# A change to a kernel

A Trainium2 kernel in Tile. Each change is traced through the code before it is run; then its result is given, and at the end why.

## The inputs

From the reference program:

~~~python
D_MODEL = 1024
BATCH = 1
SEQ = 1024
DEPTH = 2
GRID_W = 64
CTX_LEN = 256
EPS = 1e-6
ROPE_THETA = 10000.0
F32 = jnp.float32
A_HEADS = 4
A_QK_DIM = 64
A_V_DIM = 2 * A_QK_DIM
A_WIDTH = A_HEADS * A_V_DIM
A_PROJ = 2 * (A_HEADS * 2 * A_QK_DIM) + A_WIDTH
Q_BLOCK = 128
B_HEADS = 8
B_HEAD = 64
B_WIDTH = B_HEADS * B_HEAD
B_DECAY_LORA = 64
B_AAA_LORA = 64
B_GATE_LORA = 128
B_GN_EPS = 64e-5
B_PROJ = 3 * B_WIDTH + B_DECAY_LORA + B_AAA_LORA + B_GATE_LORA
C_HEADS = 8
C_HEAD = 64
C_WIDTH = C_HEADS * C_HEAD
C_GROUPS = 2
C_REP = C_HEADS // C_GROUPS
C_STATE = 128
C_CONV = 5
C_CHUNK = 128
C_CONV_DIM = C_WIDTH + 2 * C_GROUPS * C_STATE
C_PROJ = C_WIDTH + C_CONV_DIM + 2 * C_HEADS
D_HEADS = 4
D_KEY = 64
D_VAL = 128
D_WIDTH = D_HEADS * D_VAL
D_GATE_LORA = 16
D_GATE_TAU = 16.0
D_CHUNK = 64
D_PROJ = 2 * D_HEADS * D_KEY + 2 * D_WIDTH + D_GATE_LORA
MLP_HIDDEN = 4 * D_MODEL
EVEN_IN = A_PROJ + B_PROJ
ODD_IN = C_PROJ + D_PROJ
MIX_WIDTH = A_WIDTH + B_WIDTH
~~~

The reference program's inputs, by name, type and shape:

~~~text
x: float32 [1, 1024, 1024]
c: float32 [1, 1024]
ctx: float32 [1, 256, 1024]
c_ctx: float32 [1024]
l0_mod_w: float32 [1024, 6144]
l0_mod_b: float32 [6144]
l0_norm1: float32 [1024]
l0_norm2: float32 [1024]
l0_w_in: float32 [1024, 3328]
l0_w_out: float32 [1024, 1024]
l0_mlp_w1: float32 [1024, 4096]
l0_mlp_w2: float32 [4096, 1024]
l0_lam_q1: float32 [64]
l0_lam_k1: float32 [64]
l0_lam_q2: float32 [64]
l0_lam_k2: float32 [64]
l0_subln: float32 [128]
l0_mu: float32 [1792]
l0_w0_f: float32 [512]
l0_w2_f: float32 [64, 512]
l0_w0_b: float32 [512]
l0_w2_b: float32 [64, 512]
l0_a0: float32 [512]
l0_a2: float32 [64, 512]
l0_g2: float32 [128, 512]
l0_k_k: float32 [512]
l0_k_a: float32 [512]
l0_r_k: float32 [512]
l0_lnx_w: float32 [512]
l0_lnx_b: float32 [512]
l1_mod_w: float32 [1024, 6144]
l1_mod_b: float32 [6144]
l1_norm1: float32 [1024]
l1_norm2: float32 [1024]
l1_w_in: float32 [1024, 3104]
l1_w_out: float32 [1024, 1024]
l1_mlp_w1: float32 [1024, 4096]
l1_mlp_w2: float32 [4096, 1024]
l1_conv_w: float32 [5, 1024]
l1_conv_b: float32 [1024]
l1_dt_bias_f: float32 [8]
l1_a_log_f: float32 [8]
l1_dt_bias_b: float32 [8]
l1_a_log_b: float32 [8]
l1_d_skip: float32 [8]
l1_ssm_norm: float32 [512]
l1_gk_up_f: float32 [16, 256]
l1_gk_b_f: float32 [256]
l1_gk_up_b: float32 [16, 256]
l1_gk_b_b: float32 [256]
l1_gla_norm: float32 [128]
final_norm: float32 [1024]
~~~

## The kernel

This version passes the check below. Parts that the changes do not touch are left out, as marked.

~~~python
import math
from contextlib import ExitStack, contextmanager
from itertools import chain
import numpy as np
import concourse.bass as bass
import concourse.tile as tile
from concourse import mybir
F32 = mybir.dt.float32
F32R = mybir.dt.float32r
I32 = mybir.dt.int32
AF = mybir.ActivationFunctionType
ALU = mybir.AluOpType
AX = mybir.AxisListType
P = 128
NCTX = 256
NLAT = 1024
NT = NCTX + NLAT
ALL_GROUPS = ((0, 256), (256, 512), (768, 512))
LAT_GROUPS = ((256, 512), (768, 512))
END_GROUPS = ((256, 512), (0, 256), (768, 256))
# ... lines 21 to 23 left out
class Net:
    def __init__(self, es, tc, ins):
        self.es, self.tc, self.nc, self.ins = es, tc, tc.nc, ins
        pool = lambda name, bufs=1, **k: es.enter_context(tc.tile_pool(name=name, bufs=bufs, **k))
        self.const = pool("const")
        self.frame(NCTX, NT)
        self.dram = pool("dram", 1, space=DRAM)
        self.nq, self.ps = 0, None
        self.nw = (3, 3)
        self.nadat, self.nsq, self.pool_adds = 2, 4, False
        self.mod_tag = "si"
# ... lines 35 to 37 left out
    def pools(self, **kw):
        with ExitStack() as es:
            for k, b in kw.items():
                setattr(self, k, es.enter_context(self.tc.tile_pool(name=k, bufs=b)))
            yield
    def banks(self, turn, **kw):
        if self.ps:
            self.ps.__exit__(None, None, None)
        self.ps = self.tc.tile_pool(name="ps", bufs=1, space=PSUM)
        self.bank = self.ps.__enter__()
        self.nb, self.turn = kw, turn
# ... lines 49 to 53 left out
        whi = self.wp.tile([P, w], F32R, name="whi", tag="whi", bufs=self.nw[1])
        wlo = self.wp.tile([P, w], F32R, name="wlo", tag="wlo", bufs=self.nw[1])
        self.split(whi, wlo, raw, "a", "g")
        return whi, wlo
    def psum(self, n=512, tag=None):
        if tag is None:
            tag = self.turn[self.nq % len(self.turn)]
            self.nq += 1
        return self.bank.tile([P, n], F32, name=tag, tag=tag, bufs=self.nb[tag])
    def mm3(self, out, pairs, start=True, stop=True):
        n = len(pairs)
        for i, ((lh, ll), (rh, rl)) in enumerate(pairs):
            self.nc.tensor.matmul(out, lh, rh, start=start and i == 0, stop=False)
            self.nc.tensor.matmul(out, lh, rl, start=False, stop=False)
            self.nc.tensor.matmul(out, ll, rh, start=False, stop=stop and i == n - 1)
# ... lines 69 to 90 left out
        for _ in range(iters):
# ... lines 92 to 138 left out
    def mods(self, pool, bufs, modw, modb, which, names):
# ... lines 140 to 144 left out
    def mod_gain(self, g, scale, name):
        out = self.const.tile([P, 8, 2], F32, name=name)
        self.nc.vector.scalar_tensor_tensor(out=out, in0=scale, scalar=1.0, in1=g.unsqueeze(2).to_broadcast([P, 8, 2]),
                                            op0=ALU.add, op1=ALU.mult)
        return out
    def rms_rows(self, pool, xs, g0, gn, eps=1e-6):
        nc = self.nc
        s = slice(g0, g0 + gn)
        nb = gn // P
# ... lines 154 to 170 left out
        rs = self.rsqrt_small(pool, ssq, nb, 1.0 / 1024, eps, f"n{nb}")
# ... lines 172 to 178 left out
    def ada(self, pool, xs, gain, shift, groups, save=None, ready=False):
# ... lines 180 to 184 left out
        def fill(q):
# ... lines 186 to 190 left out
            for i, (x, (h, l)) in enumerate(zip(xs, out)):
# ... lines 192 to 207 left out
                for part, src in enumerate((h, l) if save is not None else ()):
                    nc.sync.dma_start(out=save[i, part][:, s], in_=src[:, s].bitcast(F32))
        fill.rms = rms
        return out, fill
    def normalize(self, pool, xs, groups):
        for g0, gn in groups:
            rows = self.rms_rows(pool, xs, g0, gn)
            for x in xs:
                self.nc.vector.tensor_tensor(out=x[:, g0 : g0 + gn], in0=x[:, g0 : g0 + gn], in1=rows, op=ALU.mult)
    def projs(self, ws, h, groups, evicts):
# ... lines 218 to 234 stand in the diff
        for g0, gn in groups:
            ps = self.psum(gn, tag)
            self.mm3(ps, [((whi[:, k * P : k * P + P], wlo[:, k * P : k * P + P]),
                           (h[k][0][:, g0 : g0 + gn], h[k][1][:, g0 : g0 + gn])) for k in range(n)])
            evict(ps, g0, gn)
    def mlp(self, pool, xs, h, w1, w2, gate, groups, aside=iter(()), after=None, wide=None):
        nc = self.nc
        NH = 32
        wide = wide or groups
        hid = {}
        def tile(j):
            w = self.wload(w1[j])
            hh = pool.tile([P, self.nt], F32R, name="hidh", tag="hidh", bufs=3)
            hl = pool.tile([P, self.nt], F32R, name="hidl", tag="hidl", bufs=3)
            def evict(ps, g0, gn):
                r = pool.tile([P, 512], F32, name="relu", tag="relu", bufs=1)[:, :gn]
                nc.scalar.activation(out=r, in_=ps, func=AF.Relu)
                nc.gpsimd.tensor_tensor(out=r, in0=r, in1=r, op=ALU.mult)
                self.split(hh[:, g0 : g0 + gn], hl[:, g0 : g0 + gn], r, eng_lo="v")
            hid[j] = (hh, hl)
            return w, evict
        def up(j):
            w, evict = tile(j)
            self.proj(w, h, wide, evict)
            next(aside, None)
        def down(c):
            ws = [self.wload(w2[j]) for j in (2 * c, 2 * c + 1)]
            hs = [hid.pop(2 * c), hid.pop(2 * c + 1)]
# ... lines 263 to 287 left out
class Rwkv:
    HC = 0.5 * math.exp(-0.5)
    def __init__(self, net, k):
        self.n, self.nc, self.k = net, net.nc, k
        d = net.dram
        self.kr = [d.tile([10, P, 2, 4, P], F32, name=f"rw_kr{i}") for i in range(2)]
        self.bk = [d.tile([P, 4, 20, 2, 64], F32, name=f"rw_bk{i}") for i in range(2)]
# ... lines 295 to 300 left out
    def shifted(self, pool, w, h, j, tag):
# ... lines 302 to 306 left out
        def evict(ps, g0, gn):
            o = g0 + (1 if g0 < NCTX else 3)
            nc.scalar.copy(out=t[:, o : o + gn], in_=ps)
            nc.scalar.activation(out=u[:, g0 : g0 + gn], in_=ps, func=AF.Copy, scale=k["om"][:, j : j + 1])
# ... lines 311 to 316 left out
    def lora(self, pool, wd_ad, gd):
        nc = self.nc
        tw = wd_ad[0:64, :]
        sg = pool.tile([P, NT], F32, name="rw_sg", tag="rw_sg", bufs=1)
        nc.scalar.activation(out=tw, in_=tw, func=AF.Tanh)
        nc.scalar.activation(out=sg, in_=gd, func=AF.Tanh, scale=0.5)
        nc.vector.tensor_scalar(out=sg, in0=sg, scalar1=0.5, scalar2=0.5, op0=ALU.mult, op1=ALU.add)
        return tw, wd_ad, sg
# ... lines 325 to 331 stand in the diff
        for g0, gn in ALL_GROUPS:
            ps = n.psum(gn)
            nc.tensor.matmul(ps, a2[64:128, cols], wd_ad[64:128, g0 : g0 + gn], start=True, stop=True)
            nc.scalar.activation(out=a[:, g0 : g0 + gn], in_=ps, func=AF.Tanh, scale=0.5, bias=one("ha0"))
        nc.scalar.activation(out=a, in_=a, func=AF.Copy, scale=0.5, bias=0.5)
        kk = pool.tile([P, NT], F32, name="rw_kk", tag="rw_kk", bufs=1)
        nc.scalar.activation(out=kk, in_=kf, func=AF.Copy, scale=one("k_k"))
        sq = tmp("rw_sq")
        nc.scalar.activation(out=sq, in_=kk, func=AF.Square)
# ... lines 341 to 346 left out
        for g0, gn in ALL_GROUPS:
# ... lines 348 to 361 left out
        for g0, gn in ALL_GROUPS:
# ... lines 363 to 367 left out
        for g0, gn in ALL_GROUPS:
# ... lines 369 to 372 left out
        for d in range(2):
# ... lines 374 to 379 left out
            for b0 in (0, 4, 8):
                nb = min(4, 10 - b0)
# ... lines 382 to 388 left out
        for d, (w2, hw0) in enumerate(((w2f, "hw0f"), (w2b, "hw0b"))):
# ... lines 390 to 409 left out
            for src, e, eng, to in ((kk, E[:, :, 0:64], nc.vector, 0), (kka, Ei, nc.gpsimd, (0, 1)),
# ... lines 411 to 415 left out
                if eng is nc.vector:
                    nc.sync.dma_start(out=self.kr[d][:, :, to, i].rearrange("w p t -> p w t"), in_=t.rearrange("p (w t) -> p w t", t=P))
                    continue
                for rows, slot in zip((slice(0, 64), slice(64, P)), to):
                    nc.sync.dma_start(out=self.bk[d][rows, i, :, slot], in_=chunks(t)[rows])
    def start(self, pool):
        self.pool = pool
        self.S = pool.tile([P, 2, 4, 64], F32, name="S", tag="S", bufs=2)
        self.nc.vector.memset(self.S, 0.0)
# ... lines 425 to 449 stand in the diff
                    for hh in range(2):
                        rows = slice(64 * hh, 64 * hh + 64)
                        nc.tensor.matmul(ps[hh][:, i * P : i * P + P], bk[d][rows, i, c], kr[d][rows, :, i, tok], start=True, stop=True)
# ... lines 453 to 474 stand in the diff
        for c in range(2):
            ps = n.psum(512, "rw")
            for d in range(2):
                sa, sb = o["sc"][d, c]
                for i in range(4):
                    cc = slice(i * 64, i * 64 + 64)
# ... lines 481 to 509 stand in the diff
            odd = lambda t: t.rearrange("p u (b h t) -> p u b h t", h=2, t=half)[:, :, :, 1]
            tt, wt = T([P, NU, 32], "itt"), T([P, NU, 32], "iwt")
            nc.vector.transpose(out=tt, in_=v)
            ps = n.psum(512, "rw")
            for q in range(NU):
# ... lines 515 to 530 stand in the diff
        for r in dn:
            nc.gpsimd.tensor_copy(out=u[r, :, 32:64], in_=v[r])
        ps = n.psum(512, "rw")
# ... lines 534 to 540 stand in the diff
                nc.vector.tensor_scalar(out=wt[dn[hh]], in0=src, scalar1=-1.0, scalar2=None, op0=ALU.mult)
            else:
                nc.scalar.activation(out=wt[dn[hh]], in_=src, func=AF.Copy, scale=-1.0)
        ps = n.psum(512, "rw")
# ... lines 545 to 558 stand in the diff
        last = sw == 9 and c == 1
        tok = slice(c * 64, c * 64 + 64)
        units = [(d, i, hh, rows) for d in range(2) for i in range(4) for hh, rows in enumerate((A, B))]
        part = lambda t, d, i: t[:, (4 * d + i) * 64 : (4 * d + i) * 64 + 64]
        kr, sav, S = o["kr"], o["sav"][c], self.S
# ... lines 564 to 576 stand in the diff
        cc = lambda i: slice(i * 64, i * 64 + 64)
        if not last:
# ... lines 579 to 585 stand in the diff
            nc.vector.tensor_tensor(out=s8(Sn), in0=s8(Sn), in1=self.end[:, 2 * sw + c, :].unsqueeze(2).to_broadcast([P, 8, 64]), op=ALU.mult)
            self.S = Sn
        ps = n.psum(512, "rw")
        for q, (d, i, hh, rows) in enumerate(units):
            nc.tensor.matmul(part(ps, d, i)[rows], S[rows, d, i], kr[d][rows, 1, i, tok], start=q < 2, stop=False)
        for q, (d, i, hh, rows) in enumerate(units):
# ... lines 592 to 622 stand in the diff
        load = lambda src: self.loaded(pool, src)
        flat = lambda t: t.rearrange("p i t -> p (i t)")
        t, bv, g = load(self.yd[w]), load(self.bv[:, :, s].rearrange("i p t -> p i t")), load(self.g[:, :, s].rearrange("i p t -> p i t"))
        yc = pool.tile([P, 4, P], F32, name="po_y", tag="po_y", bufs=PY)
        way = lambda x, back: x[:, :, ::-1] if back else x
        nc.gpsimd.tensor_tensor(out=yc, in0=way(y, d == 1), in1=way(t, d == 0), op=ALU.add)
        ps = n.psum(512, tag)
# ... lines 630 to 636 left out
        ps = n.psum(512, tag)
# ... lines 638 to 648 left out
        for part, t in enumerate((hi, lo)):
# ... lines 650 to 656 left out
class Attn:
    def __init__(self, net, k):
        self.n, self.nc, self.k = net, net.nc, k
        d = net.dram
        mk = lambda nm: [[d.tile([P, NT], F32, name=f"at_{nm}{h}{s}") for s in "hl"] for h in range(4)]
# ... lines 662 to 703 stand in the diff
        lo = pool.tile([P, 512], F32R, name="at_lo", tag="at_lo", bufs=1)[:, :gn]
# ... lines 705 to 713 stand in the diff
            for b in range(gn // P):
                nc.tensor.transpose(ps[:, b * P : b * P + P], t[:, b * P : b * P + P], n.ident)
# ... lines 716 to 722 stand in the diff
        l4 = lamv.rearrange("p (a b) -> p a b", b=2)
        nc.vector.tensor_tensor(out=pr, in0=l4[:, :, 0], in1=l4[:, :, 1], op=ALU.mult)
        ps = n.psum(2)
        for m in range(2):
            nc.tensor.matmul(ps[:, m : m + 1], pr[:, m : m + 1].to_broadcast([P, P]), n.ones, start=True, stop=True)
        e = pool.tile([P, 2], F32, name="lam_e")
        nc.scalar.activation(out=e, in_=ps, func=AF.Exp)
        nl = pool.tile([P, 1], F32, name="lam_n")
        nc.vector.tensor_tensor(out=nl, in0=e[:, 1:2], in1=e[:, 0:1], op=ALU.subtract)
        nc.vector.tensor_scalar(out=nl, in0=nl, scalar1=-(0.8 - 0.6 * math.exp(0.0)), scalar2=None, op0=ALU.add)
# ... lines 733 to 739 stand in the diff
                if qp == 0:
                    kv = self.load(hd)
                o = self.queries(hd, qp)
                for b in range(2):
# ... lines 744 to 753 stand in the diff
    def tile(self, nm, dt=F32R, w=NT, bufs=1):
        return self.pool.tile([P, w], dt, name=nm, tag=nm, bufs=bufs)
    def load(self, hd):
        n, nc, tl = self.n, self.nc, self.tile
        K = []
        for m in range(2):
            k = tl(f"ak{m}")
            for half in range(2):
                nc.sync.dma_start(out=k[64 * half : 64 * half + 64].bitcast(F32), in_=self.kk[hd][half][64 * m : 64 * m + 64])
# ... lines 763 to 765 left out
        self.rz = self.pool.tile([P, 10], F32, name="a_rz", tag="a_rz", bufs=2)
        return K, v
    def queries(self, hd, qp):
# ... lines 769 to 771 left out
        for m in range(2):
            qh, ql = tl(f"aqh{m}", F32R, 256, 2), tl(f"aql{m}", F32R, 256, 2)
            for half in range(2):
                nc.sync.dma_start(out=qh[64 * half : 64 * half + 64].bitcast(F32),
                                  in_=self.q[hd][0][64 * m : 64 * m + 64, qp * 256 : qp * 256 + 256])
                nc.sync.dma_start(out=ql[64 * half : 64 * half + 64].bitcast(F32),
                                  in_=self.q[hd][1][64 * m : 64 * m + 64, qp * 256 : qp * 256 + 256])
            QS.append((qh, ql))
        return dict(q=QS, nk=256 if qp == 0 else NT, mx=tiny("a_mx"), z=tiny("a_z"), r=tiny("a_r"), e={}, rz=self.rz, part=slice(2 * qp, 2 * qp + 2))
    def scores(self, o, K, b, m):
# ... lines 782 to 813 stand in the diff
            if k2 < nb:
                ps = n.psum(512, "mm")
                for kk in range(2):
                    c = slice(k2 * 256 + kk * P, k2 * 256 + kk * P + P)
                    for b in range(2):
                        nc.tensor.transpose(ps[:, kk * 256 + b * P : kk * 256 + b * P + P], es[b, 0][:, c], n.ident)
                ws.append(tl("a_w", F32, 512, 3))
# ... lines 821 to 836 left out
        rs = n.rsqrt_small(self.pool, ms, 10, 1.0 / 128, 1e-5, "at")
        nc.vector.tensor_tensor(out=rs, in0=rs, in1=rz, op=ALU.mult)
        for g0, gn in ALL_GROUPS:
# ... lines 840 to 850 left out
class Ssd:
    def __init__(self, net, k):
# ... lines 853 to 857 left out
        self.bt = d.tile([10, P, 256], F32, name="ss_bt")
# ... lines 859 to 861 left out
    def conv_in(self, pool, j):
# ... lines 863 to 866 left out
        def evict(ps, g0, gn):
            o = g0 + (2 if g0 < NCTX else 6)
            nc.scalar.copy(out=t[:, o : o + gn], in_=ps)
        return t, evict
    def conv(self, pool, t, j, ctx):
        nc, k = self.nc, self.k
        f = pool.tile([P, NT], F32, name="cv_f", tag="cv_f", bufs=2)
        for o, s, m in ((0, 0, 256), (260, 256, 1024))[1 - ctx :]:
            dst = f[:, s : s + m]
# ... lines 876 to 882 left out
    def by_token(self, pool, f, dst):
        n, nc = self.n, self.nc
        for b0 in range(0, 10, 4):
            nb = min(4, 10 - b0)
# ... lines 887 to 892 left out
    def feature(self, pool, t, j):
        nc = self.nc
        f = self.conv(pool, t, j, j < 6)
        dst, i = ((self.xf, j) if j < 4 else (self.bf, j - 4) if j < 6 else (self.cf, j - 6))
# ... lines 897 to 899 left out
    def gate(self, pool, w, h, j):
        nc = self.nc
        def evict(ps, g0, gn):
            z = pool.tile([P, 512], F32, name="zg", tag="zg", bufs=3)[:, :gn]
            nc.scalar.activation(out=z, in_=ps, func=AF.Silu)
            nc.sync.dma_start(out=self.z[j][:, g0 - NCTX : g0 - NCTX + gn], in_=z)
# ... lines 906 to 918 left out
        ps = n.psum(320, "sp")
# ... lines 920 to 927 left out
        ps = n.psum(480, "sp")
        for s, nm in enumerate(("upto", "from", "all")):
# ... lines 930 to 941 left out
    def scan(self, pool, ypool):
        n, nc = self.n, self.nc
        self.pool = pool
        T = self.tile
# ... lines 946 to 977 left out
    def tile(self, shape, nm, bufs=1):
        return self.pool.tile(shape, F32, name=nm, tag=nm, bufs=bufs)
    def intra(self, w):
        n, nc, k, T = self.n, self.nc, self.k, self.tile
# ... lines 982 to 1006 left out
                nc.tensor.matmul(pd, k["after" if d == 0 else "before"], rl.rearrange("p h t -> p (h t)"), start=d == 0, stop=d == 1)
# ... lines 1008 to 1012 left out
        py = n.psum(512, "mm")
# ... lines 1014 to 1027 left out
        n, nc, k, T = self.n, self.nc, self.k, self.tile
# ... lines 1029 to 1031 left out
        pe, py = n.psum(512, "sp"), n.psum(512, "mm")
# ... lines 1033 to 1044 left out
        n, nc, k, T = self.n, self.nc, self.k, self.tile
# ... lines 1046 to 1056 left out
        rs = n.rsqrt_small(self.pool, ss, 2, 1.0 / 256, 1e-6, "ss")
# ... lines 1058 to 1065 left out
class Gla:
# ... lines 1067 to 1085 left out
    def values(self, pool, w, h, j):
        n, nc = self.n, self.nc
        def evict(ps, g0, gn):
            t = pool.tile([P, 512], F32, name="zg", tag="zg", bufs=3)[:, :gn]
            nc.scalar.copy(out=t, in_=ps)
            vt = pool.tile([P, 4, P], F32, name="gf_vt", tag="gf_vt", bufs=2)[:, : gn // P]
            ps = n.psum(gn, "ss")
            for b in range(gn // P):
                nc.tensor.transpose(ps[:, b * P : b * P + P], t[:, b * P : b * P + P], n.ident)
            nc.scalar.copy(out=vt, in_=ps.rearrange("p (w f) -> p w f", f=P))
            nc.sync.dma_start(out=self.vt[g0 : g0 + gn, j, :].rearrange("(w p) f -> p w f", p=P), in_=vt)
        n.proj(w, h, ALL_GROUPS, evict)
    def gate(self, pool, w, h, j):
        n, nc = self.n, self.nc
        def evict(ps, g0, gn):
            t = pool.tile([P, 512], F32, name="zg", tag="zg", bufs=3)[:, :gn]
            nc.scalar.activation(out=t, in_=ps, func=AF.Silu)
            nc.sync.dma_start(out=self.g[j][:, g0 - NCTX : g0 - NCTX + gn], in_=t)
# ... lines 1104 to 1106 left out
        self.L = {}
# ... lines 1108 to 1200 left out
    def scan(self, pool, keep):
        n, nc = self.n, self.nc
        T = lambda shape, nm, bufs=1: pool.tile(shape, F32, name=nm, tag=nm, bufs=bufs)
        self.y = [keep.tile([P, NLAT], F32, name="gy", tag="g5" if h < 2 else "g4", bufs=6 if h < 2 else 2) for h in range(4)]
        S = []
# ... lines 1206 to 1210 left out
        R = (slice(0, 64), slice(64, 128))
# ... lines 1212 to 1250 left out
    def post(self, pool, o):
        n, nc, k = self.n, self.nc, self.k
        for h in range(4):
            for s in (slice(0, 512), slice(512, 1024)):
                g = pool.tile([P, 512], F32, name="gp_g", tag="gp_g", bufs=2)
                sq = pool.tile([P, 512], F32, name="gp_sq", tag="gp_sq", bufs=1)
                nc.sync.dma_start(out=g, in_=self.g[h][:, s])
                y = self.y[h][:, s]
                nc.scalar.activation(out=sq, in_=y, func=AF.Square)
                ss = n.psum(4, "si")
                for b in range(4):
                    nc.tensor.matmul(ss[:, b : b + 1], sq[:, b * P : b * P + P], n.ones, start=True, stop=True)
                rs = n.rsqrt_small(pool, ss, 4, 1.0 / 128, 1e-6, "gl")
                bc = n.psum(512, "si")
                for b in range(4):
                    nc.tensor.matmul(bc[:, b * P : b * P + P], rs[:, b : b + 1].to_broadcast([P, P]), n.ident, start=True, stop=True)
                nc.vector.scalar_tensor_tensor(out=y, in0=y, scalar=k["gla_norm"], in1=bc, op0=ALU.mult, op1=ALU.mult)
                nc.vector.tensor_tensor(out=y, in0=y, in1=g, op=ALU.mult)
                n.split(o[h][0][:, s], o[h][1][:, s], y, "a")
                yield
# ... lines 1271 to 1283 left out
def masks():
    p=np.arange(128); s=p%64; t=np.arange(64)
    S,T_=s[:,None],t[None,:]
# ... lines 1287 to 1317 left out
ODD={}
# ... lines 1319 to 1327 left out
def pack_inputs(inp):
# ... lines 1329 to 1371 left out
    for l, m in enumerate(ms):
# ... lines 1373 to 1375 left out
CUTS = (0, 256, 384, 1152, 1280)
PL = 3
# ... lines 1378 to 1395 stand in the diff
        nc = n.nc
        dma = nc.sync.dma_start
        n.consts(I["ident"], I["sel"])
        k0, k1 = {}, {}
        def packed(pool, k, nm):
            t = pool.tile([P, I[nm].shape[1]], F32, name="t_" + nm)
            dma(out=t, in_=I[nm])
            k.update({s: t[:, a:b] for s, (a, b) in off[nm].items()})
# ... lines 1404 to 1407 left out
        L = lambda name: tc.tile_pool(name=name, bufs=1)
        R = lambda name: tc.tile_pool(name=name, bufs=1, side="right")
        usual = lambda: n.banks(("sp", "ss"), mm=3, sp=2, si=1, ss=2)
        usual()
        es.callback(lambda: n.ps.__exit__(None, None, None))
        def load_x(pool, src, groups):
            a = groups[0][0]
            xs = [pool.tile([P, n.nt], F32, name=f"x{i}") for i in range(8)]
# ... lines 1416 to 1418 left out
        def finish(steps):
            for _ in steps:
                pass
        def mix_steps(xs, w, k0, o, gate, groups, ms=range(8), tags=None):
            for m in ms:
                def evict(ps, g0, gn, m=m):
                    xg = xs[m][:, g0 : g0 + gn]
                    j = 1 if g0 < n.nctx else 0
                    nc.vector.scalar_tensor_tensor(out=xg, in0=ps, scalar=gate[:, m, j : j + 1], in1=xg, op0=ALU.mult, op1=ALU.add)
# ... lines 1428 to 1431 left out
        mix_out = lambda *a, **k: finish(mix_steps(*a, **k))
# ... lines 1433 to 1437 left out
        small = lambda nm, w: n.const.tile([P, w], F32, name=nm)
        for d, s in (("hw0f", "w0_f"), ("hw0b", "w0_b"), ("ha0", "a0"), ("hm", "mu")):
            k0[d] = small(d, k0[s].shape[1])
            nc.vector.tensor_scalar(out=k0[d], in0=k0[s], scalar1=0.5, scalar2=None, op0=ALU.mult)
        k0["om"] = small("om", 14)
        nc.vector.tensor_scalar(out=k0["om"], in0=k0["mu"], scalar1=-1.0, scalar2=1.0, op0=ALU.mult, op1=ALU.add)
        k0["subln8"] = small("subln8", 1)
        nc.vector.tensor_scalar(out=k0["subln8"], in0=k0["subln"], scalar1=1.0 - (0.8 - 0.6 * math.exp(0.0)), scalar2=None, op0=ALU.mult)
# ... lines 1446 to 1453 stand in the diff
                (sh, sc), mods = mods0(npool, MRAW, (0, 1), "sh1", "sc1")
# ... lines 1455 to 1494 stand in the diff
        xres = ExitStack()
        xp = xres.enter_context(R("xp"))
        npool = xres.enter_context(R("np"))
        with R("o") as op:
            def loaded(src, i, cuts=(0, NT)):
                t = op.tile([P, 2, NT], F32R, name="o", tag="o", bufs=4)
                for a, b in zip(cuts, cuts[1:]):
                    dma(out=t[:, :, a:b].bitcast(F32), in_=src[i][:, :, a:b].rearrange("s p t -> p s t"))
                return t[:, 0], t[:, 1]
# ... lines 1504 to 1512 stand in the diff
            n.act = acts.enter_context(tc.tile_pool(name="act", bufs=16))
            for k in (0, 2):
                mix_out(xs, I["wout0"], k, os[k : k + 2], g1, ALL_GROUPS[:2], tags=("mm", "sp"))
            h, fill = n.ada(npool, xs, gain2, sh2, ALL_GROUPS)
            fill(0)
            fill(1)
            mix_out(xs, I["wout0"], 0, os, g1, ALL_GROUPS[2:], tags=("mm", "sp"))
            fill(2)
# ... lines 1521 to 1529 left out
        for g0, gn in LAT_GROUPS:
# ... lines 1531 to 1534 left out
        W = lambda nm, j: n.wload(I["win1"][ODD[nm] + j])
        with L("gates") as gp, L("conv") as cp:
# ... lines 1537 to 1553 left out
            for j in range(2, 8):
                t, evict = sd.conv_in(cp, j)
# ... lines 1556 to 1559 left out
        with R("glt") as pp, L("feat") as fp:
            aside = chain(gl.scores(pp, ap), gl.decayed(pp, keep), gl.scan(gls, keep))
# ... lines 1562 to 1573 left out
        with L("sy") as syp, L("sscan") as sp:
# ... lines 1575 to 1581 left out
            xs = load_x(es.enter_context(R("xp")), lambda i: x1[i], ((0, NLAT),))
# ... lines 1583 to 1586 left out
            done = []
# ... lines 1588 to 1595 left out
        npool = es.enter_context(L("np"))
        n.act = es.enter_context(tc.tile_pool(name="act", bufs=16))
        h, fill = n.ada(npool, xs, gain2, sh2b, END_GROUPS)
# ... lines 1599 to 1603 left out
        def scale(q):
# ... lines 1605 to 1624 left out
def kernel(**inputs):
# ... lines 1626 to 1631 left out
    I = {k: nc.dram_tensor(f"in_{k}_dram", v.shape, _mybir.dt.float32, kind="ExternalInput").ap() for k, v in arrays.items()}
# ... lines 1633 to 1638 left out
~~~

## The check

Each version is built for the chip and then run in the instruction-level simulator with its race detector on. The run must end, and the outputs must be finite and agree with the reference within bounds. A version can fail by a data race, a semaphore race, a deadlock, NaN or inf, wrong values, a read of memory that it has not written, or a refusal by the build. The simulator fills memory that was never written with NaN and refuses most reads of bytes that still belong to an earlier tile. Tile gives a tile its slot at its first write; tiles of one tag take their slots in the order in which the code first writes them, while other ready work may be reordered; a deadlock over slots is found when the kernel is built.

## Change 1, to the kernel above

~~~diff
--- before.py
+++ after.py
@@ -218,17 +218,6 @@
         for g in groups:
             for w, e in zip(ws, evicts):
                 self.proj(w, h, (g,), e)
-    def proj_steps(self, w, h, g0, gn, evict):
-        (whi, wlo), n = w, len(h)
-        ps = self.psum(gn)
-        s = slice(g0, g0 + gn)
-        for k, (hh, hl) in enumerate(h):
-            c = slice(k * P, k * P + P)
-            self.mm3(ps, [((whi[:, c], wlo[:, c]), (hh[:, s], hl[:, s]))], start=k == 0, stop=k == n - 1)
-            if k < n - 1:
-                yield
-        evict(ps)
-        yield
     def proj(self, w, h, groups, evict, tag="mm"):
         whi, wlo = w
         n = len(h)
@@ -325,7 +314,7 @@
     def pair(self, pool, i, r, kf, v, lora, w2f, w2b, a2, g2):
         n, nc, k = self.n, self.nc, self.k
         tw, wd_ad, sg = lora
-        tmp = lambda nm: pool.tile([P, NT], F32, name=nm, tag="rw_tmp", bufs=5)
+        tmp = lambda nm: pool.tile([P, NT], F32, name=nm, tag="rw_tmp", bufs=4)
         cols = slice(i * P, i * P + P)
         one = lambda nm, idx=i: k[nm][:, idx : idx + 1]
         a = tmp("rw_a")
@@ -425,25 +414,26 @@
     @staticmethod
     def natural(d, sw):
         return sw if d == 0 else (1 - sw if sw < 2 else 11 - sw)
-    def prep(self, sw):
+    def front(self, sw, o):
         n, nc, k, pool = self.n, self.nc, self.k, self.pool
         T = lambda shape, nm, bufs=1: pool.tile(shape, F32, name=nm, tag=nm, bufs=bufs)
         kr, bk = [], []
         for d in range(2):
-            kr.append(T([P, 2, 4, P], "rkr", 4))
+            kr.append(T([P, 2, 4, P], "rkr", 6))
             nc.sync.dma_start(out=kr[d], in_=self.kr[d][sw])
-            bk.append(T([P, 4, 2, P], "rbk", 2))
+            bk.append(T([P, 4, 2, P], "rbk", 4))
             nc.sync.dma_start(out=bk[d], in_=self.bk[d][:, :, 2 * sw : 2 * sw + 2].rearrange("p i c s t -> p i c (s t)"))
-        sav = [[T([P, 2, 256], f"sav{hh}", 4) for hh in range(2)] for c in range(2)]
+        sav = [[T([P, 2, 256], f"sav{hh}", 6) for hh in range(2)] for c in range(2)]
         for c in range(2):
             for hh, rows in enumerate((slice(64, P), slice(0, 64))):
                 for d in range(2):
                     src = self.vt[d][sw * P + c * 64 : sw * P + c * 64 + 64, hh].rearrange("t i f -> t (i f)")
                     nc.sync.dma_start(out=sav[c][hh][rows, d], in_=src)
-        mb = T([P, 2, 2, 4, 64], "imb", 1)
+        mb = T([P, 2, 2, 4, 64], "imb", 2)
         sc, bt = {}, {}
-        for d in range(2):
-            for c in range(2):
+        o.update(kr=kr, sc=sc, bt=bt, sav=sav)
+        for c in range(2):
+            for d in range(2):
                 tok = slice(c * 64, c * 64 + 64)
                 ps = [n.psum(512, "rw") for _ in range(2)]
                 for i in range(4):
@@ -453,22 +443,22 @@
                 sc[d, c] = []
                 for hh in range(2):
                     rows = slice(64 * hh, 64 * hh + 64)
-                    s = T([P, 4, P], f"rs{hh}", 6)
+                    s = T([P, 4, P], f"rs{hh}", 10)
                     nc.vector.tensor_tensor(out=s, in0=ps[hh].rearrange("p (i t) -> p i t", i=4),
                                             in1=k["scmask"].unsqueeze(1).to_broadcast([P, 4, P]), op=ALU.mult)
                     nc.gpsimd.tensor_tensor(out=mb[rows, d, c], in0=s[rows, :, 0:64], in1=k["d8"][rows].unsqueeze(1).to_broadcast([64, 4, 64]), op=ALU.mult)
                     sc[d, c].append(s)
-                self.pump()
+                yield
                 ps = n.psum(512, "rw")
                 for i in range(4):
                     nc.tensor.transpose(ps[:, i * P : i * P + P], bk[d][:, i, c], n.ident)
-                bt[d, c] = T([P, 4, P], "rbt", 6)
+                bt[d, c] = T([P, 4, P], "rbt", 10)
                 nc.scalar.copy(out=bt[d, c], in_=ps.rearrange("p (i f) -> p i f", i=4))
-                self.pump()
-        o = dict(kr=kr, sc=sc, bt=bt, sav=sav)
-        o["u"] = self.inverse(mb.rearrange("p d c i t -> p (d c i) t"), sc)
-        self.values(o)
-        return o
+                yield
+        yield from self.blocks(mb.rearrange("p d c i t -> p (d c i) t"), o)
+    def back(self, o):
+        yield from self.values(o)
+        yield from self.inverse(o)
     def values(self, o):
         n, nc = self.n, self.nc
         o["bv"] = self.pool.tile([P, 2, 512], F32, name="rbv", tag="rbv", bufs=2)
@@ -481,29 +471,38 @@
                     oc = slice(d * 256 + i * 64, d * 256 + i * 64 + 64)
                     nc.tensor.matmul(ps[0:64, oc], sa[64:128, i, 0:64], o["sav"][c][0][64:128, d, cc], start=True, stop=True)
                     nc.tensor.matmul(ps[64:128, oc], sb[0:64, i, 0:64], o["sav"][c][1][0:64, d, cc], start=True, stop=True)
-            self.pump()
             nc.scalar.copy(out=o["bv"][:, c], in_=ps)
-    def inverse(self, mb, sc):
+            yield
+    def blocks(self, mb, o):
         n, nc, k, pool = self.n, self.nc, self.k, self.pool
         NU = 16
         T = lambda shape, nm, bufs=2: pool.tile(shape, F32, name=nm, tag=nm, bufs=bufs)
-        of = lambda q: sc[q // 8, q // 4 % 2]
         mc = T([P, NU, NB], "imc")
         nc.vector.tensor_reduce(out=mc, in_=mb.rearrange("p u (b t) -> p u t b", t=NB), op=ALU.add, axis=AX.X)
         nc.gpsimd.tensor_tensor(out=mc, in0=mc, in1=k["neg8"].unsqueeze(1).to_broadcast([P, NU, NB]), op=ALU.add)
         mr = T([P, NU, NB, NB], "imr", 1)
         for j in range(NB):
             nc.vector.stream_shuffle(out=mr[:, :, j:NB, j], in_=mc[:, :, j:NB], mask=[b + j for b in range(0, 32, NB) for _ in range(NB)])
+            if j % 2:
+                yield
         uc = T([P, NU, NB], "iuc")
         nc.gpsimd.tensor_copy(out=uc, in_=k["eye8"].unsqueeze(1).to_broadcast([P, NU, NB]))
         pr = T([P, NU, NB], "ipr")
         for t in range(1, NB):
             nc.vector.tensor_tensor(out=pr[:, :, 0 : t + 1], in0=uc[:, :, 0 : t + 1], in1=mr[:, :, t, 0 : t + 1], op=ALU.mult)
             nc.vector.tensor_reduce(out=uc[:, :, t], in_=pr[:, :, 0 : t + 1], op=ALU.add, axis=AX.X, negate=True)
+            yield
         nb = 32 // NB
-        v = T([P, NU, 32], "id")
+        v = T([P, NU, 32], "id", 4)
         nc.gpsimd.tensor_tensor(out=v.rearrange("p u (b t) -> p u b t", t=NB), in0=uc.unsqueeze(2).to_broadcast([P, NU, nb, NB]),
                                 in1=k["blk8"].rearrange("p (b t) -> p b t", t=NB).unsqueeze(1).to_broadcast([P, NU, nb, NB]), op=ALU.mult)
+        o["v"] = v
+    def inverse(self, o):
+        n, nc, k, pool = self.n, self.nc, self.k, self.pool
+        NU = 16
+        T = lambda shape, nm, bufs=2: pool.tile(shape, F32, name=nm, tag=nm, bufs=bufs)
+        of = lambda q: o["sc"][q // 8, q // 4 % 2]
+        v = o["v"]
         units = lambda ps: ps.rearrange("p (i t) -> p i t", i=NU)
         quads = [(hh, b, slice(64 * hh + 32 * b, 64 * hh + 32 * b + 32)) for b in range(2) for hh in range(2)]
         for half in (8, 16)[NB // 16 :]:
@@ -515,16 +514,16 @@
                 for hh, b, r in quads:
                     nc.tensor.matmul(ps[r, q * 32 : q * 32 + 32], of(q)[hh][r, q % 4, 32 * b : 32 * b + 32], tt[r, q], start=True, stop=True)
             nc.scalar.activation(out=wt, in_=units(ps), func=AF.Copy, scale=-1.0)
-            self.pump()
+            yield
             ps = n.psum(512, "rw")
             for q in range(NU):
                 for hh, b, r in quads:
                     nc.tensor.matmul(ps[r, q * 32 : q * 32 + 32], wt[r, q], v[r, q], start=True, stop=True)
             mask = odd(k[f"o{half}"].bitcast(I32).unsqueeze(1)).to_broadcast([P, NU, 16 // half, half])
             nc.vector.copy_predicated(out=odd(v), data=odd(units(ps)), mask=mask)
-            self.pump()
+            yield
         up, dn = [slice(0, 32), slice(64, 96)], [slice(32, 64), slice(96, 128)]
-        u = T([P, NU, 64], "iu")
+        u = T([P, NU, 64], "iu", 2)
         tt, wt = T([P, NU, 32], "itt"), T([P, NU, 32], "iwt")
         nc.vector.transpose(out=tt, in_=v)
         nc.gpsimd.tensor_scalar(out=u[:, :, 0:32], in0=v, scalar1=k["top"][:, 0:1], scalar2=1.0, op0=ALU.mult, op1=ALU.mult)
@@ -534,7 +533,7 @@
         for q in range(NU):
             for hh in range(2):
                 nc.tensor.matmul(ps[dn[hh], q * 32 : q * 32 + 32], of(q)[hh][up[hh], q % 4, 32:64], tt[up[hh], q], start=True, stop=True)
-        self.pump()
+        yield
         for hh in range(2):
             src = units(ps[dn[hh]])
             if hh:
@@ -545,14 +544,14 @@
         for q in range(NU):
             for hh in range(2):
                 nc.tensor.matmul(ps[up[hh], q * 32 : q * 32 + 32], wt[dn[hh], q], v[dn[hh], q], start=True, stop=True)
-        self.pump()
+        yield
         for hh in range(2):
             src = units(ps[up[hh]])
             if hh:
                 nc.vector.tensor_copy(out=u[up[hh], :, 32:64], in_=src)
             else:
                 nc.scalar.copy(out=u[up[hh], :, 32:64], in_=src)
-        return u
+        o["u"] = u
     def step(self, sw, c, o):
         n, nc, pool = self.n, self.nc, self.pool
         A, B = slice(0, 64), slice(64, 128)
@@ -564,13 +563,13 @@
         ps = n.psum(512, "rw")
         for d, i, hh, rows in units:
             nc.tensor.matmul(part(ps, d, i)[rows], kr[d][rows, 0, i, tok], S[rows, d, i], start=True, stop=True)
-        self.pump()
+        yield
         pm = pool.tile([P, 512], F32, name="rpm", tag="rpm", bufs=2)
         nc.vector.tensor_tensor(out=pm, in0=o["bv"][:, c], in1=ps, op=ALU.add)
         ps = n.psum(512, "rw")
         for d, i, hh, rows in units:
             nc.tensor.matmul(part(ps, d, i)[rows], o["u"][rows, 8 * d + 4 * c + i], part(pm, d, i)[rows], start=True, stop=True)
-        self.pump()
+        yield
         flat = lambda t: t.rearrange("p d f -> p (d f)")
         nc.scalar.activation(out=flat(sav[0][A]), in_=ps[A], func=AF.Copy, scale=-1.0)
         nc.vector.tensor_scalar(out=flat(sav[1][B]), in0=ps[B], scalar1=-1.0, scalar2=None, op0=ALU.mult)
@@ -579,7 +578,7 @@
             ps = n.psum(512, "rw")
             for d, i, hh, rows in units:
                 nc.tensor.matmul(part(ps, d, i)[rows], o["bt"][d, c][:, i, 64 * hh : 64 * hh + 64], sav[hh][:, d, cc(i)], start=True, stop=True)
-            self.pump()
+            yield
             Sn = pool.tile([P, 2, 4, 64], F32, name="S", tag="S", bufs=2)
             s8 = lambda t: t.rearrange("p d i t -> p (d i) t")
             nc.vector.tensor_tensor(out=s8(Sn), in0=s8(S), in1=ps.rearrange("p (u t) -> p u t", u=8), op=ALU.add)
@@ -592,31 +591,33 @@
             nc.tensor.matmul(part(ps, d, i)[rows], sav[hh][:, d, cc(i)], o["sc"][d, c][hh][:, i, 64:P], start=False, stop=q >= 14)
         if c == 0:
             o["y"] = pool.tile([P, 2, 4, P], F32, name="ryt", tag="ryt", bufs=2)
-        self.pump()
+        yield
         nc.scalar.copy(out=o["y"][:, :, :, tok].rearrange("p d i t -> p (d i) t"), in_=ps.rearrange("p (u t) -> p u t", u=8))
-        self.pump()
+        yield
         if c == 1:
             for d in range(2):
                 w, y = self.natural(d, sw), o["y"][:, d]
                 if w in self.half:
-                    self.done.append((w, d, y))
+                    self.post(self.out, w, d, y, "rw")
                 else:
                     self.half.add(w)
                     nc.sync.dma_start(out=self.yd[w], in_=y)
-    def scan(self, pool, pump):
+    def window(self, sw, o):
+        for c in range(2):
+            yield from self.step(sw, c, o)
+    def scan(self, pool, aside):
         self.start(pool)
-        self.pump = pump
-        self.half, self.done = set(), []
-        pre = self.prep(0)
+        self.half = set()
+        os = [{} for _ in range(12)]
+        for g in (self.front(0, os[0]), self.back(os[0]), self.front(1, os[1])):
+            for _ in g:
+                pass
         for sw in range(10):
-            for c in range(2):
-                self.step(sw, c, pre)
-            if sw < 9:
-                pre = self.prep(sw + 1)
-            for w, d, y in self.done:
-                self.post(self.out, w, d, y, "rw")
-            self.done = []
-            yield
+            turn = [self.window(sw, os[sw])] + [self.back(os[sw + 1])] * (sw < 9) + [self.front(sw + 2, os[sw + 2])] * (sw < 8)
+            for g in range(2):
+                next(aside, None)
+            while turn:
+                turn = [g for g in turn if next(g, 0) is None]
     def post(self, pool, w, d, y, tag):
         n, nc, k = self.n, self.nc, self.k
         s = slice(w * P, w * P + P)
@@ -662,42 +663,24 @@
         self.q, self.kk = mk("q"), mk("k")
         self.v = [d.tile([P, 10, P], F32, name=f"at_v{h}") for h in range(4)]
         self.o = d.tile([4, 2, P, NT], F32, name="at_o")
-    def project(self, pool, h, W, rope, groups, base=0):
-        for i in range(4):
-            for w, dst, scale in ((i, self.q[i], 0.125), (4 + i, self.kk[i], 1.0)):
-                w = W(w)
-                for g0, gn in groups:
-                    yield from self.qk(pool, w, h, dst, scale, rope, g0, gn, base)
-            w = W(8 + i)
-            for g0, gn in groups:
-                yield from self.val(pool, w, h, self.v[i], g0, gn, base)
-    def by_group(self, pool, hs, W, rope):
-        nc = self.nc
-        for g0, gn in ALL_GROUPS:
-            h = []
-            for k in range(8):
-                pair = [pool.tile([P, 512], F32R, name="hg", tag="hg", bufs=16) for _ in range(2)]
-                for part, t in enumerate(pair):
-                    nc.sync.dma_start(out=t[:, :gn].bitcast(F32), in_=hs[k, part][:, g0 : g0 + gn])
-                h.append(pair)
-            rg = pool.tile([P, 2, 512], F32, name="rope", tag="rope", bufs=1)
-            if g0 >= NCTX:
-                nc.sync.dma_start(out=rg, in_=rope.rearrange("p (a t) -> p a t", a=2)[:, :, g0 - NCTX : g0 - NCTX + gn])
-            yield from self.project(pool, h, W, rg, ((g0, gn),), g0)
-    def qk(self, pool, w, h, dst, scale, rope, g0, gn, base):
+    def project(self, pool, h, W, rope, i):
+        self.qk(pool, W(i), h, self.q[i], 0.125, rope)
+        self.qk(pool, W(4 + i), h, self.kk[i], 1.0, rope)
+        self.val(pool, W(8 + i), h, self.v[i])
+    def qk(self, pool, w, h, dst, scale, rope):
         n, nc = self.n, self.nc
-        def evict(ps):
+        def evict(ps, g0, gn):
             t = pool.tile([P, 512], F32, name="at_t", tag="at_t", bufs=2)[:, :gn]
             nc.scalar.activation(out=t, in_=ps, func=AF.Copy, scale=scale)
             if g0 >= NCTX:
-                o = g0 - max(base, NCTX)
+                o = g0 - NCTX
                 s = pool.tile([P, 512], F32, name="at_s", tag="at_s", bufs=1)[:, :gn]
                 nc.vector.stream_shuffle(out=s, in_=t, mask=SWAP16)
                 nc.vector.tensor_tensor(out=s, in0=s, in1=rope[:, 1, o : o + gn], op=ALU.mult)
                 nc.gpsimd.tensor_tensor(out=t, in0=t, in1=rope[:, 0, o : o + gn], op=ALU.mult)
                 nc.vector.tensor_tensor(out=t, in0=t, in1=s, op=ALU.add)
             self.store(pool, t, dst, g0, gn)
-        yield from n.proj_steps(w, h, g0 - base, gn, evict)
+        n.proj(w, h, ALL_GROUPS, evict)
     def store(self, pool, t, dst, g0, gn):
         n, nc = self.n, self.nc
         hi = pool.tile([P, 512], F32R, name="at_hi", tag="at_hi", bufs=2)[:, :gn]
@@ -705,9 +688,9 @@
         n.split(hi, lo, t)
         for s, d in zip((hi, lo), dst):
             nc.sync.dma_start(out=d[:, g0 : g0 + gn], in_=s.bitcast(F32))
-    def val(self, pool, w, h, dst, g0, gn, base):
+    def val(self, pool, w, h, dst):
         n, nc = self.n, self.nc
-        def evict(ps):
+        def evict(ps, g0, gn):
             t = pool.tile([P, 512], F32, name="at_t", tag="at_t", bufs=2)[:, :gn]
             nc.scalar.copy(out=t, in_=ps)
             ps = n.psum(gn)
@@ -716,7 +699,7 @@
             vt = pool.tile([P, 512], F32, name="at_s", tag="at_s", bufs=1)[:, :gn]
             nc.scalar.copy(out=vt, in_=ps)
             nc.sync.dma_start(out=dst.rearrange("p w f -> p (w f)")[:, g0 : g0 + gn], in_=vt)
-        yield from n.proj_steps(w, h, g0 - base, gn, evict)
+        n.proj(w, h, ALL_GROUPS, evict)
     def lam(self, pool, lamv):
         n, nc = self.n, self.nc
         pr = pool.tile([P, 2], F32, name="lam_pr")
@@ -733,7 +716,6 @@
         self.nlam = nl
     def heads(self, pool):
         self.pool = pool
-        self.ps = self.n.psum(2 * NT, "at")
         ahead = iter(())
         for hd in range(4):
             for qp in range(5):
@@ -744,10 +726,10 @@
                     for m in range(2):
                         self.scores(o, kv[0], b, m)
                         yield
-                        for _ in range(0 if b else 3 + m):
+                        for _ in range(2 if b + m else 0):
                             if next(ahead, 0) is None:
                                 yield
-                self.factors(o)
+                    self.differ(o, b)
                 ahead = self.mix(hd, qp, kv[1], o)
         for _ in ahead:
             yield
@@ -782,32 +764,30 @@
         n, nc = self.n, self.nc
         q, nk = slice(b * P, b * P + P), o["nk"]
         e = o["e"][b, m] = self.tile(f"a_e{m}", F32, bufs=E_BUFS)
-        ps = self.ps[:, m * NT : m * NT + NT]
+        ps = n.psum(1536, f"at{m}")
         qh, ql = o["q"][m]
-        for s in ((0, 512), (512, 1024), (1024, 1280)) if m == 0 else ((256, 768), (768, 1280), (0, 256)):
-            if s[0] < nk:
-                s = slice(s[0], min(s[1], nk))
-                nc.tensor.matmul(ps[:, s], qh[:, q], K[m][:, s], start=True, stop=False)
-                nc.tensor.matmul(ps[:, s], ql[:, q], K[m][:, s], start=False, stop=True)
+        for k0 in range(0, nk, 512):
+            s = slice(k0, min(k0 + 512, nk))
+            nc.tensor.matmul(ps[:, s], qh[:, q], K[m][:, s], start=True, stop=False)
+            nc.tensor.matmul(ps[:, s], ql[:, q], K[m][:, s], start=False, stop=True)
         mx = o["mx"][:, b, m : m + 1]
         nc.vector.tensor_reduce(out=mx, in_=ps[:, :nk], op=ALU.max, axis=AX.X, negate=True)
         nc.scalar.activation(out=e[:, :nk], in_=ps[:, :nk], func=AF.Exp, bias=mx, accum_out=o["z"][:, b, m : m + 1])
-    def factors(self, o):
+    def differ(self, o, b):
         nc = self.nc
-        z, r = o["z"], o["r"]
+        z, r, nk = o["z"][:, b], o["r"][:, b], o["nk"]
         nc.vector.reciprocal(out=r, in_=z)
-        nc.vector.tensor_copy(out=o["rz"][:, o["part"]], in_=r[:, :, 0])
-        o["f"] = self.pool.tile([P, 2], F32, name="a_f", tag="a_f", bufs=2)
-        nc.vector.scalar_tensor_tensor(out=o["f"], in0=r[:, :, 1], scalar=self.nlam, in1=z[:, :, 0], op0=ALU.mult, op1=ALU.mult)
+        nc.gpsimd.tensor_copy(out=o["rz"][:, o["part"].start + b : o["part"].start + b + 1], in_=r[:, 0:1])
+        f = self.pool.tile([P, 1], F32, name="a_f", tag="a_f", bufs=4)
+        nc.vector.scalar_tensor_tensor(out=f, in0=r[:, 1:2], scalar=self.nlam, in1=z[:, 0:1], op0=ALU.mult, op1=ALU.mult)
+        e0, e1 = o["e"][b, 0][:, :nk], o["e"][b, 1][:, :nk]
+        nc.vector.scalar_tensor_tensor(out=e0, in0=e1, scalar=f, in1=e0, op0=ALU.mult, op1=ALU.add)
     def mix(self, hd, qp, v, o):
         n, nc, tl = self.n, self.nc, self.tile
-        nk, es, f, nb = o["nk"], o["e"], o["f"], o["nk"] // 256
+        es, nb = o["e"], o["nk"] // 256
         if qp == 0:
             self.oT = tl("a_o", F32)
         oT, rz = self.oT, o["rz"]
-        for b in range(2):
-            e0, e1 = es[b, 0][:, :nk], es[b, 1][:, :nk]
-            nc.vector.scalar_tensor_tensor(out=e0, in0=e1, scalar=f[:, b : b + 1], in1=e0, op0=ALU.mult, op1=ALU.add)
         po = n.psum(256, "po")
         ws = []
         for k2 in range(nb + 1):
@@ -1378,18 +1358,6 @@
 NSQ = 1
 MRAW = 12
 PY = 1
-RATE = 1.1
-class Pump:
-    def set(self, gen, rate):
-        self.gen, self.rate, self.due = gen, rate, 0.0
-    def __call__(self):
-        self.due += self.rate
-        while self.due >= 1:
-            self.due -= 1
-            next(self.gen, None)
-    def finish(self):
-        for _ in self.gen:
-            pass
 def network(tc, I, off, out):
     with ExitStack() as es:
         n = Net(es, tc, I)
@@ -1446,8 +1414,7 @@
         rw, at = Rwkv(n, k0), Attn(n, k0)
         mods0 = lambda pool, bufs, which, *names: n.mods(pool, bufs, I["modw0"], k0["mod_b"], which, names)
         mods1 = lambda pool, bufs, which, *names: n.mods(pool, bufs, I["modw1"], k1["mod_b"], which, names)
-        hs = n.dram.tile([8, 2, P, NT], F32, name="h0")
-        with n.pools(wp=1, mo=1, act=16):
+        with n.pools(wp=1, act=16):
             with R("xp") as xp, R("np") as npool:
                 xs = load_x(xp, lambda i: I["xT"][:, i], ALL_GROUPS)
                 n.normalize(npool, xs, ALL_GROUPS)
@@ -1455,40 +1422,39 @@
                 n.mod_tag = "mm"
                 finish(mods)
                 n.mod_tag = "si"
-                h, fill = n.ada(npool, xs, n.mod_gain(k0["norm1"], sc, "gain1"), sh, ALL_GROUPS, hs, True)
+                h, fill = n.ada(npool, xs, n.mod_gain(k0["norm1"], sc, "gain1"), sh, ALL_GROUPS, None, True)
                 for q in range(3):
                     fill(q)
-            (g1, sh2, sc2, g2), mods = mods0(n.mo, 6, (2, 3, 4, 5), "g1", "sh2", "sc2", "g2")
             W = lambda t: n.wload(I["win0"][t])
             with R("prep") as pp:
                 lo = pp.tile([P, 1536], F32, name="lora")
                 dma(out=lo, in_=I["lora"])
                 n.resets(pp)
+                rope = pp.tile([P, 2, NLAT], F32, name="rope")
+                dma(out=rope, in_=I["rope"].rearrange("p (a t) -> p a t", a=2))
                 lw = lo[0:64, 0:512], lo[0:64, 512:1024], lo[:, 0:512], lo[:, 1024:1536]
                 wdad = rw.shifted(pp, W(24), h, 12, "f_lo")
                 gd = rw.shifted(pp, W(25), h, 13, "f_v")
                 lr = rw.lora(pp, wdad, gd)
                 for i in range(4):
                     kf = rw.shifted(pp, W(16 + i), h, 4 + i, "f_k")
-                    next(mods), next(mods)
                     r = rw.shifted(pp, W(12 + i), h, i, "f_r")
                     v = rw.shifted(pp, W(20 + i), h, 8 + i, "f_v")
-                    next(mods), next(mods)
                     rw.pair(pp, i, r, kf, v, lr, *lw)
+                    at.project(pp, h, W, rope, i)
+            at.lam(n.const, k0["lamv"])
+        heads = L("at")
+        n.banks(("rw",), rw=8)
+        with R("post") as rw.out, R("scan") as sp, n.pools(mo=1):
+            (g1, sh2, sc2, g2), mods = mods0(n.mo, 4, (2, 3, 4, 5), "g1", "sh2", "sc2", "g2")
+            n.mod_tag = "rw"
+            rw.scan(sp, mods)
             finish(mods)
-            at.lam(n.const, k0["lamv"])
             gain2 = n.mod_gain(k0["norm2"], sc2, "gain2")
-        heads = L("at")
-        n.banks(("mm",), mm=2, rw=6)
-        n.nw = (2, 2)
-        with R("post") as rw.out, R("scan") as sp:
-            pump = Pump()
-            with n.pools(wp=1), L("atprep") as pp:
-                pump.set(at.by_group(pp, hs, W, I["rope"]), RATE)
-                finish(rw.scan(sp, pump))
-                pump.finish()
-        n.banks(("mm",), mm=2, po=1, at=1)
+        n.mod_tag = "si"
+        n.banks(("mm",), at0=1, at1=1, mm=1, po=1)
         finish(at.heads(heads.__enter__()))
+        usual()
         n.wp = es.enter_context(R("wp"))
         n.nw = (2, 3)
         n.nadat, n.nsq, n.pool_adds = 2, NSQ, True
@@ -1504,9 +1470,8 @@
             os = [loaded(rw.o, i, CUTS) for i in range(4)]
             xs = load_x(xp, lambda i: I["xT"][:, i], ALL_GROUPS)
             for k in (0, 2):
-                mix_out(xs, I["wout0"], 4 + k, os[k : k + 2], g1, ALL_GROUPS, tags=("mm",))
+                mix_out(xs, I["wout0"], 4 + k, os[k : k + 2], g1, ALL_GROUPS, tags=("mm", "sp"))
             os = [loaded(at.o, i) for i in range(4)]
-            usual()
             heads.__exit__(None, None, None)
             m0.__exit__(None, None, None)
             acts = ExitStack()
~~~

### Trace

1. Hunks in order.
 - `proj_steps` is removed.
 - `rw_tmp` goes from 5 to 4 slots of 5 KiB.
 - `prep` becomes the generators `front`/`back`. Slots: rkr 4→6, rbk 2→4, sav0/1 4→6, imb 1→2, rs0/1 6→10, rbt 6→10. Loop order is now c outer, d inner.
 - `inverse` is split into `blocks` and `inverse`; id goes to 4 slots, iu stays at 2.
 - `step` yields; `post` is called inside it.
 - `scan` interleaves window(sw), back(sw+1), front(sw+2) and two `aside` steps.
 - Attention projection moves into the prep phase with full-width `h` and an 8 KiB rope tile.
 - `scores` uses PSUM tags at0/at1 (1536 wide). `differ` replaces `factors`, per b.
 - `Pump` and the `h0` DRAM tile go. The mods move into the scan under tag rw. Banks are rw=8, then at0, at1, mm, po; `usual()` comes earlier.

2. PSUM counts. Scan: `n.banks(("rw",), rw=8)` is 8 banks. Heads: 1536 × 4 = 6144 B = 3 banks each for at0 and at1, plus mm 1 and po 1, making 8. The old form was 2560 × 4 = 10240 B = 5 banks, +2 +1 = 8. Matmul slices start at 0, 512 and 1024 and end at 1280, so each stays in one 2 KiB bank. For nk=256 the only slice is 0:256. Every slice has its own start/stop pair, so no group crosses a bank, as the Trainium skill's PSUM page requires. Closed.

3. Projection in prep. `self.qk(pool, W(i), h, ...)` goes to `n.proj(w, h, ALL_GROUPS, evict)`, which calls `evict(ps, g0, gn)`; the new evicts take those three. `h` comes from `ada` as pairs over NT columns, and the act pool stays open. Rope offset: g0=256 gives o=0, g0=768 gives o=512, ending at 1024 = NLAT. Rope is loaded by `dma(out=rope, ...)` before the first read. The value evict takes `n.psum(gn)` from sp/ss, while its own ps is in mm and has already been copied out. Dropping `hs` leaves `save=None`, and the `enumerate(... else ())` skips the store. Closed.

4. Does `rw_tmp` at 4 starve `pair`? Printed tmps are rw_a and rw_sq. The rest of the body, with E, Ei and the per-source t, is left out, so the peak number live cannot be counted. Nothing printed shows a fifth live tile. This stays an unverified risk.

5. Scan slots, rs. The prelude writes front 0 (tiles 1-4) and front 1 (5-8) of each rs tag. In turn sw=0, front(2) writes tile 9 in round 1 and tile 10 in round 3, with ten slots. Tile 11, (c1,d0), comes in round 5 and needs tile 1, sc[0,0] of window 0. Its last reader is the y matmul `o["sc"][d, c][hh][:, i, 64:P]` in step c=0, issued before that step's fourth yield, in round 4. Tile 12 in round 7 needs tile 2, freed likewise. Tile 13 belongs to the next turn and needs tile 3, read by window 0's c=1; `while turn` has run that window out. With the c-outer order ten are enough. Middle turn sw=4 repeats this. At sw=8 the front is absent, at sw=9 the back as well.

6. rbt: tile 11 is written in round 6, and tile 1 is last read by the Sn matmuls in round 3. rkr: three windows × 2 = 6. sav per hh: three windows × 2 = 6. rbk is read only in its own front, and 4 cover two windows. imb 2 is likewise front-local. All close.

7. Values passed by `o`. back(sw+1) reads `o["v"]`, set at the end of front(sw+1) in the preceding turn. u and bv have 2 slots: sw and sw+1 are live, and the slot reused is that of sw-1, finished. id needs 2 live and has 4. `o.update(kr=kr, sc=sc, bt=bt, sav=sav)` stores the same dicts filled afterwards. `values` reads rows 64:128 of sav[c][0] and 0:64 of sav[c][1]; `step` writes only the opposite halves. No stale read.

8. Generator mechanics. `[x] * (sw < 9)` gives one item or none. `os` has 12 entries and the highest index is 11. A yield returns None and keeps the generator; exhaustion returns 0 and drops it. The last window's `if not last` branch skips one yield harmlessly. Closed.

9. PSUM pressure under rw. Across a yield a window holds one tile and back holds one; front consumes its pair and its transpose before yielding. A mods accumulator may be held too. Post is called plainly, with tag rw, and printed lines take two. Eight slots exceed this. Could a held front pair block step's reads through tag order? In step 5 the freeing reads precede the blocked write in program order, so no cycle forms.

10. post. `self.post(self.out, w, d, y, "rw")` reads `self.yd[w]`, written by the earlier window that added w to `half`. Natural indices: d=0 gives sw; d=1 gives 1,0,9,8,...,2. The second visit always has a completed store ahead of it in code, and the DRAM tile dependency is tracked. The y tile has 2 slots and waits for the store or post reader. Closed.

11. Mods in the scan. `mod_tag = "rw"` is set after `mods0(...)` returns and before the first `next`. The first mods call sets "mm" in the same place, which suggests that the tag is read inside the generator; the body is left out. Twenty `next` calls, then `finish(mods)` before `mod_gain`, while mo is open. Whether the results outlive the pool rests on left-out lines; previously mo also closed before g1 was used.

12. Space in the scan, in KiB. After: rkr 24, rbk 16, sav 24, imb 8, rs 40, rbt 20, rbv 8, imc/iuc/ipr 3 and imr 4 (taking NB=8, as the names say), id 8, iu 8, itt/iwt 8, S 4, rpm 4, ryt 8 = 187, plus four mods buffers. Before: the same tags come to 131, wp at (2,2) adds 24 if raw has nw[0] slots, and atprep adds 32+4+12 = 48, total 203. At 4 KiB a raw buffer the new total is 187+16 = 203, equal; a larger buffer is unlikely, since 12 of them stood beside act (80) and x (40). Post and const are the same on both sides. Prep: +8 +12 −5 minus six mo buffers: −9 at 4 KiB, +3 at 2 KiB. No overflow shown; the whole total cannot be formed.

13. Attention order. `differ(o, b)` runs after both scores for b. z[:, b] is written by both `accum_out`s, then the reciprocal, then f from r[:,1], nlam and z[:,0]: −λ z0/z1, as before. The rz column is part.start + b, so 0..9 are all filled over five qp. The GpSimd copy is SBUF to SBUF, legal. `mix` starts after both b, so its transposes see combined e0.

14. Slots there. Mix now advances 2, 2, 2 steps per block instead of 7 in b=0. With few E_BUFS, an exp may wait for the preceding mix's transposes, which come later in code. Those need only mm, po and a_w, none held by that exp, so they proceed. mm at one slot: each transpose tile is copied to `a_w`. The tail of mix is partly left out; two mm tiles live there would block, but no printed line does that.

15. After heads, `usual()` gives mm and sp, matching `tags=("mm", "sp")`. `n.nw = (2, 3)` is set before the next wloads. Closed.

16. Weighing. No certain fault appears. The riskiest new access is front(sw+2)'s third rs write, closed by the y matmuls of step c=0 one round earlier. What remains is the unseen peak of rw_tmp (deadlock), then space. The forecast is a pass.

Verdict before the run: it passes the check (chance of passing: 80 in 100).

### Result

The version read memory that it had not written, or went out of bounds.

~~~text
RuntimeError: Attempt to read data for sbuf tensor a_o_13892 (id: 1350) accessed memory that's potentially conflicting with
  - sav0_8884 (line 419, 
~~~

## Trying a fix

The message says that a read of `a_o` met bytes still belonging to `sav0` of the closed scan pool, so part of `a_o` was never written. Its remainder, with the reader, is cut. No step found this: step 14 counts 2+2+2 advances of `mix` against 7, but weighs only slots. For `nk` = 1280, `nb` = 5 and `range(nb + 1)` has six rounds. With one yield a round, as is likely, six `next` calls stop at the sixth yield; the seventh runs the tail, which likely copies `po` into `oT`. The line `range(2 if b + m else 0)` set it off: `ahead = self.mix(...)` then drops an unfinished generator. Only the last block is drained. A repair must exhaust `ahead` before replacing it; draining there holds for any yield count. The scan drains `turn`, and `finish(mods)` its aside.

~~~diff
--- before.py
+++ after.py
@@ -731,4 +731,6 @@
                                 yield
                     self.differ(o, b)
+                for _ in ahead:
+                    yield
                 ahead = self.mix(hd, qp, kv[1], o)
         for _ in ahead:
~~~

Every `mix` now reaches its end before the next one starts, so all five column blocks of `a_o` are written and each head is finished. No tile or slot is added. The restored tails use the single `mm` bank, but the last head's tail was already drained and built with it. The transposes that free `a_e0` keep their places. Remaining risk is a fault in the scan's values or in a left-out tail line that the stop concealed; a pass is likely. Chance of passing: 85 in 100.

The patched version passed the check.

The pass confirms that `mix` was being dropped unfinished; it does not show how many yields the left-out lines hold, which the first try guessed, as it did the `po` copy. The patch cures the fault and keeps the 2, 2, 2 spacing, but whatever the six calls leave of a `mix` is emitted after the block's last scores. A larger count in `range(2 if b + m else 0)` would be another place. The patched version was not run on a chip.

## Why change 1 failed

A generator emits instructions only as far as it is driven: that rule is Python's, in the code, and neither Tile nor the chip can order or wait for an instruction that was never emitted. Before the change, the advances `3 + m` at b = 0 came to seven, enough to exhaust the longest `mix` before its variable was reassigned. A chip would be harmed too: stale SBUF bytes would likely enter the attention output.

The trace in hindsight. Step 14 held the number and passed over it: "Mix now advances 2, 2, 2 steps per block instead of 7 in b=0." It asked only about slots and PSUM, and assumed that each mix still ended. Six against seven was a disagreement with the passing code's constant. It should have been tested against the trips of `range(nb + 1)`, the plain overwrite `ahead = self.mix(...)`, and the single drain after both loops. With the yields left out, that would have shown a serious risk before the run, not a certainty.

Step 13's "`mix` starts after both b" holds but says nothing of completion. Step 8 checked exhaustion for the scan's generators, where `while turn` drains them, and the same question was not put to `heads`. Step 16 therefore ranked the wrong access as riskiest. The slot count of step 5 (10) and the sums of step 12 (187 and 131 KiB) recount correctly.

To carry over. When a change alters how many `next` calls a hand-driven generator gets before its variable is reassigned, count the calls against its yields plus one for the tail, at the longest case. If nothing drains it, the writes after the last yield reached are not emitted.
